# Depthwise convolution of the conformer layer: channel tiles shared out anew among the engines, the strip copies routed through DRAM, and the event timetable retuned

A Trainium2 kernel in Tile, reviewed for correctness before it was run.

## The reference

~~~python
import math
import jax, jax.numpy as jnp
from jax import lax
import numpy as np
D_MODEL = 1024
BATCH = 1
SEQ = 256
DEPTH = 4
CHUNK = 64
N_MIXERS = 3
N_RET = (DEPTH + 2) // 3
N_CONV = (DEPTH + 1) // 3
N_SB = DEPTH // 3
RET_HEADS = 4
RET_DK = D_MODEL // RET_HEADS
RET_DV = 2 * D_MODEL // RET_HEADS
ROPE_BASE = 10000.0
CONV_WIDTH = 31
SB_HEADS = 16
SB_DH = D_MODEL // SB_HEADS
SB_BLOCK = 128
D_FF = 4 * D_MODEL
EPS = 1e-6
kernel_name = "hybrid_ret_conv_stickbreak_trunk"
def rms_norm(x, w):
    xf = x.astype(jnp.float32)
    y = xf * lax.rsqrt(jnp.mean(xf * xf, axis=-1, keepdims=True) + EPS)
    return (y * w.astype(jnp.float32)).astype(x.dtype)
def layer_norm(x, w, b):
    xf = x.astype(jnp.float32)
    mu = jnp.mean(xf, axis=-1, keepdims=True)
    var = jnp.mean(jnp.square(xf - mu), axis=-1, keepdims=True)
    y = (xf - mu) * lax.rsqrt(var + EPS)
    return y * w.astype(jnp.float32) + b.astype(jnp.float32)
def apply_rotary(t, seq_len):
    half = t.shape[-1] // 2
    inv_freq = ROPE_BASE ** (-jnp.arange(half, dtype=jnp.float32) / half)
    ang = jnp.arange(seq_len, dtype=jnp.float32)[:, None] * inv_freq[None, :]
    cos = jnp.cos(ang)[:, None, :]
    sin = jnp.sin(ang)[:, None, :]
    t1, t2 = t[..., :half], t[..., half:]
    return jnp.concatenate([t1 * cos - t2 * sin, t1 * sin + t2 * cos], axis=-1)
def retention_chunkwise(q, k, v):
    b, s, h, _ = q.shape
    n = s // CHUNK
    def to_chunks(t):
        return t.reshape(b, n, CHUNK, h, -1).transpose(1, 0, 3, 2, 4)
    log_g = jnp.log(1.0 - jnp.exp2(-5.0 - jnp.arange(h, dtype=jnp.float32)))
    idx = jnp.arange(CHUNK, dtype=jnp.float32)
    intra_decay = jnp.exp(log_g[:, None, None] * jnp.abs(idx[:, None] - idx[None, :]))
    q_decay = jnp.exp(log_g[:, None] * (idx + 1.0))[..., None]
    k_decay = jnp.exp(log_g[:, None] * (CHUNK - 1.0 - idx))[..., None]
    chunk_decay = jnp.exp(log_g * CHUNK)[:, None, None]
    def step(state, inp):
        qc, kc, vc = inp
        scores = jnp.einsum('bhcd,bhsd->bhcs', qc, kc) * intra_decay
        out = (jnp.einsum('bhcs,bhse->bhce', scores, vc)
               + jnp.einsum('bhcd,bhde->bhce', qc * q_decay, state))
        state = state * chunk_decay + jnp.einsum('bhsd,bhse->bhde', kc * k_decay, vc)
        return state, out
    state0 = jnp.zeros((b, h, q.shape[-1], v.shape[-1]), jnp.float32)
    _, out = lax.scan(step, state0, (to_chunks(q), to_chunks(k), to_chunks(v)))
    return out.transpose(1, 0, 3, 2, 4).reshape(b, s, h, -1)
def retention_mixer(xn, w_in, q_gain, k_gain, gn_w, gn_b, w_out):
    b, s, _ = xn.shape
    proj = xn @ w_in
    q, k, v, g = jnp.split(proj, [D_MODEL, 2 * D_MODEL, 4 * D_MODEL], axis=-1)
    q = rms_norm(q.reshape(b, s, RET_HEADS, RET_DK), q_gain).astype(jnp.float32)
    k = rms_norm(k.reshape(b, s, RET_HEADS, RET_DK), k_gain).astype(jnp.float32)
    v = v.reshape(b, s, RET_HEADS, RET_DV).astype(jnp.float32)
    q = apply_rotary(q, s)
    k = apply_rotary(k, s) * (RET_DK ** -0.5)
    y = retention_chunkwise(q, k, v)
    mu = jnp.mean(y, axis=-1, keepdims=True)
    var = jnp.mean(jnp.square(y - mu), axis=-1, keepdims=True)
    y = (y - mu) * lax.rsqrt(var + EPS)
    y = y * gn_w.astype(jnp.float32).reshape(RET_HEADS, RET_DV) + gn_b.astype(jnp.float32).reshape(RET_HEADS, RET_DV)
    y = y.reshape(b, s, 2 * D_MODEL).astype(xn.dtype)
    return (jax.nn.silu(g) * y) @ w_out
def conformer_conv_mixer(xn, pw1_w, pw1_b, dw_w, dw_b, ln_w, ln_b, pw2_w, pw2_b):
    h = xn @ pw1_w + pw1_b
    a, gate = jnp.split(h, 2, axis=-1)
    h = a * jax.nn.sigmoid(gate)
    h = lax.conv_general_dilated(
        h, dw_w[:, None, :].astype(h.dtype), window_strides=(1,),
        padding=[(CONV_WIDTH - 1, 0)],
        dimension_numbers=('NWC', 'WIO', 'NWC'),
        feature_group_count=D_MODEL) + dw_b
    h = layer_norm(h, ln_w, ln_b)
    h = jax.nn.silu(h).astype(xn.dtype)
    return h @ pw2_w + pw2_b
def stick_breaking_mixer(xn, w_in, q_gain, k_gain, w_out):
    b, s, _ = xn.shape
    proj = xn @ w_in
    q, k, v = jnp.split(proj, 3, axis=-1)
    q = rms_norm(q.reshape(b, s, SB_HEADS, SB_DH), q_gain).astype(jnp.float32).transpose(0, 2, 1, 3)
    k = rms_norm(k.reshape(b, s, SB_HEADS, SB_DH), k_gain).astype(jnp.float32).transpose(0, 2, 1, 3)
    v = v.reshape(b, s, SB_HEADS, SB_DH).astype(jnp.float32).transpose(0, 2, 1, 3)
    scale = SB_DH ** -0.5
    outs = []
    for b0 in range(0, s, SB_BLOCK):
        kend = b0 + SB_BLOCK
        z = jnp.einsum('bhqd,bhkd->bhqk', q[:, :, b0:kend], k[:, :, :kend]) * scale
        t_idx = b0 + jnp.arange(SB_BLOCK)
        s_idx = jnp.arange(kend)
        mask = s_idx[None, :] < t_idx[:, None]
        log_1mb = jnp.where(mask, jax.nn.log_sigmoid(-z), 0.0)
        log_w = jax.nn.log_sigmoid(z) + lax.cumsum(log_1mb, axis=3, reverse=True) - log_1mb
        a = jnp.where(mask, jnp.exp(log_w), 0.0)
        outs.append(jnp.einsum('bhqk,bhkd->bhqd', a, v[:, :, :kend]))
    y = jnp.concatenate(outs, axis=2).transpose(0, 2, 1, 3).reshape(b, s, D_MODEL).astype(xn.dtype)
    return y @ w_out
def squared_relu_mlp(xn, w1, w2):
    h = jax.nn.relu(xn @ w1)
    return (h * h) @ w2
def setup_inputs(seed: int = 0) -> dict:
    key = jax.random.key(seed)
    ks = iter(jax.random.split(key, 32))
    f32 = jnp.float32
    def nrm(shape, scale):
        return jax.random.normal(next(ks), shape, f32) * scale
    def gain(shape):
        return 1.0 + 0.02 * jax.random.normal(next(ks), shape, f32)
    D = D_MODEL
    return {
        "x": jax.random.normal(next(ks), (BATCH, SEQ, D), f32),
        "norm_mix": gain((DEPTH, D)),
        "norm_ffn": gain((DEPTH, D)),
        "ret_w_in": nrm((N_RET, D, 6 * D), D ** -0.5),
        "ret_q_norm": gain((N_RET, RET_DK)),
        "ret_k_norm": gain((N_RET, RET_DK)),
        "ret_gn_w": gain((N_RET, 2 * D)),
        "ret_gn_b": nrm((N_RET, 2 * D), 0.01),
        "ret_w_out": nrm((N_RET, 2 * D, D), (2 * D) ** -0.5),
        "conv_pw1_w": nrm((N_CONV, D, 2 * D), D ** -0.5),
        "conv_pw1_b": nrm((N_CONV, 2 * D), 0.01),
        "conv_dw_w": nrm((N_CONV, CONV_WIDTH, D), CONV_WIDTH ** -0.5),
        "conv_dw_b": nrm((N_CONV, D), 0.01),
        "conv_ln_w": gain((N_CONV, D)),
        "conv_ln_b": nrm((N_CONV, D), 0.01),
        "conv_pw2_w": nrm((N_CONV, D, D), D ** -0.5),
        "conv_pw2_b": nrm((N_CONV, D), 0.01),
        "sb_w_in": nrm((N_SB, D, 3 * D), D ** -0.5),
        "sb_q_norm": gain((N_SB, SB_DH)),
        "sb_k_norm": gain((N_SB, SB_DH)),
        "sb_w_out": nrm((N_SB, D, D), D ** -0.5),
        "ffn_w1": nrm((DEPTH, D, D_FF), D ** -0.5),
        "ffn_w2": nrm((DEPTH, D_FF, D), D_FF ** -0.5),
        "final_norm": gain((D,)),
    }
def reference(x, norm_mix, norm_ffn,
              ret_w_in, ret_q_norm, ret_k_norm, ret_gn_w, ret_gn_b, ret_w_out,
              conv_pw1_w, conv_pw1_b, conv_dw_w, conv_dw_b, conv_ln_w, conv_ln_b, conv_pw2_w, conv_pw2_b,
              sb_w_in, sb_q_norm, sb_k_norm, sb_w_out,
              ffn_w1, ffn_w2, final_norm):
    for i in range(DEPTH):
        kind = i % N_MIXERS
        j = i // N_MIXERS
        h = rms_norm(x, norm_mix[i])
        if kind == 0:
            m = retention_mixer(h, ret_w_in[j], ret_q_norm[j], ret_k_norm[j],
                                ret_gn_w[j], ret_gn_b[j], ret_w_out[j])
        elif kind == 1:
            m = conformer_conv_mixer(h, conv_pw1_w[j], conv_pw1_b[j], conv_dw_w[j], conv_dw_b[j],
                                     conv_ln_w[j], conv_ln_b[j], conv_pw2_w[j], conv_pw2_b[j])
        else:
            m = stick_breaking_mixer(h, sb_w_in[j], sb_q_norm[j], sb_k_norm[j], sb_w_out[j])
        x = x + m
        x = x + squared_relu_mlp(rms_norm(x, norm_ffn[i]), ffn_w1[i], ffn_w2[i])
    return rms_norm(x, final_norm)
_drawn_inputs = setup_inputs
def setup_inputs(seed=0):
    import zlib
    import numpy as np
    out = dict(_drawn_inputs(seed))
    spreads = {}
    factors = {'ret_q_norm': 3.941,
     'ret_k_norm': 3.81,
     'ret_gn_w': 3.886,
     'ret_gn_b': 7.832,
     'conv_pw1_b': 8.0,
     'conv_dw_b': 5.859,
     'conv_ln_w': 5.426,
     'conv_ln_b': 8.0,
     'conv_pw2_b': 7.444,
     'sb_q_norm': 28.374,
     'sb_k_norm': 27.884,
     'final_norm': 8.431}
    for name, (base, spread) in spreads.items():
        noise = np.random.default_rng([zlib.crc32(name.encode()), seed]).standard_normal(out[name].shape)
        drawn = base * np.exp(spread * noise) if base else spread * noise
        out[name] = __import__('jax').numpy.asarray(drawn.astype(out[name].dtype))
    for name, factor in factors.items():
        out[name] = (out[name] * factor).astype(out[name].dtype)
    return out
~~~

## The kernel before

This version passed the check below.

Parts that the change does not touch are left out, as marked.

~~~python
import numpy as np
from contextlib import ExitStack
import concourse.bass as bass
import concourse.tile as tile
from concourse import mybir
from concourse._compat import with_exitstack
F32 = mybir.dt.float32
F32R = mybir.dt.float32r
I32 = mybir.dt.int32
AF = mybir.ActivationFunctionType
ALU = mybir.AluOpType
AX = mybir.AxisListType
P = 128
D = 1024
S = 256
DFF = 4096
DEPTH = 4
NM = 3
RH = 4
DK = 256
DV = 512
CH = 64
CW = 31
SH = 16
DH = 64
EPS = 1e-6
DST = 6
SB_ORDER = (
    "p00 p01 r p02 p03 p10 n0 p11 p12 p13 t0 p20 n1 l0 s0 p21 w02 p22 p23 n2 w00 t1 p30 l1 p31 p32 s1"
    " w01 w12 p33 w10 t2 w11 v00 n3 l2 s2 v01 w22 v02 v03 t3 w20 v10 l3 v11 s3 w32 w21 v12 v13 w31 w30"
    " m0 m1",
    "m2 m3",
)
TP = dict(
    po1=5.8, po1s=0.82, dv0=15.2, dv0s=1.05, sum1=38.7, sha=43.0, shb=45.2, shc=52.0, dv3=48.2, dv3s=0.48,
    pe=44.0, pes=3.5, sq1=52.5, fi0=49.0,
)
PET = (2, 4, 5, 6, 7)
DVT = (0, 1, 3)
NG = 8
HW = S + NG - 1
RAWW = 8 * HW
MANUAL = {mybir.EngineType.DVE, mybir.EngineType.PE, mybir.EngineType.Pool, mybir.EngineType.Activation}
NEG = -1e30
def _b_pair(name, l, c0, nkb):
    return [(name, l, "b", kb, c0) for kb in range(nkb)]
def _plan():
    u = []
    for i in range(DEPTH):
        kind, j = i % NM, i // NM
        if kind == 0:
            for h in range(RH):
                u += _b_pair("ret_w_in", j, h * DK, 2)
                u += _b_pair("ret_w_in", j, D + h * DK, 2)
            for h in range(RH):
                u += [("ret_w_in", j, "a", kb, 2 * D + h * DV) for kb in range(4)]
            for h in range(RH):
                for p in range(2):
                    u += _b_pair("ret_w_in", j, 4 * D + h * DV + p * 256, 2)
            for g in range(2):
                for kb in range(4):
                    for p in range(2):
                        u += [("ret_w_out", j, "b", kb, (2 * g + p) * 256)]
        elif kind == 1:
            for p in range(4):
                u += _b_pair("conv_pw1_w", j, D + p * 256, 2)
                u += _b_pair("conv_pw1_w", j, p * 256, 2)
            for kb in range(2):
                for p in range(4):
                    u += [("conv_pw2_w", j, "b", kb, p * 256)]
        else:
            for b in range(4):
# ... lines 73 to 83 left out
PLAN = _plan()
NUNIT = len(PLAN)
UPC = 2
NCHUNK = NUNIT // UPC
def _pack_weights(inp):
    out = np.empty((NCHUNK, P, UPC * 1024), np.float32)
    for n, (name, l, kind, kb, c0) in enumerate(PLAN):
        w = inp[name][l]
        nk, nc_ = (4, 256) if kind == "b" else (2, 512)
# ... lines 93 to 100 left out
def _param_cols():
# ... lines 102 to 114 left out
    add("pw1b", 16)
    add("dww", len(DVT) * CW)
    add("dwp", len(PET) * NG * 4)
    add("dwb", 8)
    add("lnw", 8)
# ... lines 120 to 125 left out
PCOL, NPCOL = _param_cols()
NP0 = 2 * DEPTH * 8
def _pack_params(inp):
# ... lines 129 to 141 left out
    dw = inp["conv_dw_w"][0]
    for i, t in enumerate(DVT):
        out[:, PCOL["dww"] + i * CW : PCOL["dww"] + (i + 1) * CW] = dw[:, t * P : (t + 1) * P].T
    for i, t in enumerate(PET):
        for g in range(NG):
            for s in range(4):
                if g + s:
                    v = dw[g + NG * s - 1, t * P : (t + 1) * P].reshape(4, 32).T
                    o = PCOL["dwp"] + (i * NG + g) * 4
                    out[32 * s : 32 * s + 32, o : o + 4] = v
    put("dwb", inp["conv_dw_b"][0])
# ... lines 153 to 169 left out
CCOL, NCCOL = _const_cols()
def _consts():
# ... lines 172 to 180 left out
    put("id32", np.tile(np.eye(32), (4, 1)))
    put("sel", (r[:, None] // 32 == np.arange(4)[None, :]) / 32)
    put("sc", np.tile(np.array([[1 / 1024, 1 / 512, 1 / 256, 1 / 128]]), (P, 1)))
    half = DK // 2
    inv = np.float32(10000.0) ** (-np.arange(half, dtype=np.float32) / np.float32(half))
    ang = (np.arange(S, dtype=np.float32)[None, :] * inv[:, None].astype(np.float32)).astype(np.float32)
    put("cos", np.cos(ang.astype(np.float64)))
    put("sin", np.sin(ang.astype(np.float64)))
    t = np.arange(S)
    key, tok = t[:, None], t[None, :]
    same = key // CH == tok // CH
    for h in range(RH):
        lg = np.log(1.0 - 2.0 ** (-5.0 - h))
        m = np.where(same, np.exp(lg * np.abs(tok - key)), np.where(key < tok, np.exp(lg * (tok - key)), 0.0))
        out[:, CCOL["D"] + h * 384 : CCOL["D"] + h * 384 + 256] = m[:P]
        out[:, CCOL["D"] + h * 384 + 256 : CCOL["D"] + (h + 1) * 384] = m[P:, P:]
    return out
def v3(ap, a, b):
    return ap.rearrange("p (a b) -> p a b", a=a, b=b)
class Trunk:
    def __init__(self, ctx, tc, xT, w, prm, cst, out):
        self.tc, self.nc = tc, tc.nc
        self.w_d, self.out_d, self.x_d = w, out, xT
        pool = lambda name, bufs, **k: ctx.enter_context(tc.tile_pool(name=name, bufs=bufs, **k))
        self.cp = pool("cp", 1)
        self.raw = pool("raw", 3)
        self.wp = pool("wp", 5)
        self.zp = pool("zp", 1)
        self.big = pool("big", 36)
        self.t2 = pool("t2", 10)
        self.colp = pool("colp", 3)
        self.bc = pool("bc", 2)
        self.prp = pool("prp", 3)
        self.acc_p = pool("acc", 4, space=bass.MemoryType.PSUM)
        self.mis_p = pool("mis", 4, space=bass.MemoryType.PSUM)
        self.n = 0
        self.un = 0
        self.rawt = None
        nc = self.nc
        self.prm0 = self.cp.tile([P, NP0], F32, name="prm0", tag="prm0")
        self.prm = self.cp.tile([P, NPCOL - NP0], F32, name="prm", tag="prm")
        self.cst = self.cp.tile([P, NCCOL], F32, name="cst", tag="cst")
        self.rawt = self.raw.tile([P, RAWW], F32, name="raw0", tag="raw")
        self.ones = self.cp.tile([P, 512], mybir.dt.bfloat16, name="ones", tag="ones")
        nc.gpsimd.memset(self.ones, 1.0)
        self.warm(9)
        self.x = []
        for p in range(4):
            t = self.cp.tile([P, 512], F32, name=f"x{p}", tag=f"x{p}")
            nc.sync.dma_start(t, xT[:, p * 512 : (p + 1) * 512])
            self.x.append(t)
            if p == 0:
                nc.sync.dma_start(self.prm0, prm[:, :NP0])
            s = slice(p * 512, (p + 1) * 512)
            nc.sync.dma_start(self.rawt[:, s], w[0][:, s])
        self.raw1 = self.raw.tile([P, RAWW], F32, name="raw1", tag="raw")
        for o in range(0, UPC * 1024, 1024):
            nc.sync.dma_start(self.raw1[:, o : o + 1024], w[1][:, o : o + 1024])
        n = CCOL["D"]
        nc.sync.dma_start(self.cst[:, :n], cst[:, :n])
        nc.sync.dma_start(self.prm, prm[:, NP0:])
        self.cst_d = cst
        self.id = self.c("id", P)
    def warm(self, n):
        ps = self.mis()
        for _ in range(n):
            self.tc.keep_in_program_order(
                self.nc.tensor.matmul(ps, self.ones[:, :P], self.ones, start=True, stop=True, skip_group_check=True)
            )
    def nm(self, s):
        self.n += 1
        return f"{s}_{self.n}"
# ... lines 253 to 259 left out
    def acc(self):
        return self.acc_p.tile([P, 512], F32, name=self.nm("acc"), tag="acc")
    def mis(self):
        return self.mis_p.tile([P, 512], F32, name=self.nm("mis"), tag="mis")
    def bigt(self, dt=F32):
        return self.big.tile([P, 512], dt, name=self.nm("big"), tag="big")
    def tmp(self, n=512, dt=F32):
        return self.t2.tile([P, 512], dt, name=self.nm("t2"), tag="t2")[:, :n]
    def col(self, n, tag):
        return self.colp.tile([P, n], F32, name=self.nm(tag), tag=tag)
    def unit(self, key):
# ... lines 271 to 273 left out
        if o == 0 and self.un:
            self.rawt = self.raw1
            if self.un > UPC:
                self.rawt = self.raw.tile([P, RAWW], F32, name=self.nm("raw"), tag="raw")
                n = 1024 if self.un < 4 * UPC else UPC * 1024
                for o in range(0, UPC * 1024, n):
                    nc.sync.dma_start(self.rawt[:, o : o + n], self.w_d[self.un // UPC][:, o : o + n])
            i = self.un // UPC - DST
            if 0 <= i < RH:
                n = CCOL["D"] + i * 384
                self.tc.keep_in_program_order(nc.sync.dma_start(self.cst[:, n : n + 384], self.cst_d[:, n : n + 384]))
        o = self.un % UPC
        src = self.rawt[:, o * 1024 : (o + 1) * 1024]
        hi = self.wp.tile([P, 1024], F32R, name=self.nm("wh"), tag="wh")
        lo = self.wp.tile([P, 1024], F32R, name=self.nm("wl"), tag="wl")
# ... lines 289 to 297 left out
    def split(self, src, eng="act"):
        nc = self.nc
        o = self.bigt(F32R)
        (nc.scalar.copy if eng == "act" else nc.vector.tensor_copy)(o[:, :S], src)
        nc.vector.tensor_sub(o[:, S:], src, o[:, :S])
# ... lines 303 to 320 left out
    def bcast(self, cols, tag, bufs=2):
        nc = self.nc
        ps = self.mis()
        for t in range(2):
            nc.tensor.matmul(
                ps[:, t * P : (t + 1) * P], cols[:, t : t + 1].to_broadcast([P, P]), self.id, start=True, stop=True
            )
        b = self.bc.tile([P, S], F32, name=self.nm(tag), tag=tag, bufs=bufs)
# ... lines 329 to 335 left out
    def norm_pair(self, p, wkey, wo, sq=True):
        nc = self.nc
        x = self.x[p]
        if wkey is not None:
            for j in range(2):
                s = slice(j * S, (j + 1) * S)
                wc = self.p(wkey, wo + 2 * p + j)
                z = self.zp.tile([P, 512], F32R, name=self.nm("z"), tag=f"z{2 * p + j}")
# ... lines 344 to 350 left out
    def norm_sq(self, p):
# ... lines 352 to 356 left out
        else:
            a = self.tmp()
            (nc.vector if p == 3 and self.quick else nc.gpsimd).tensor_add(a, self.sq, q)
            self.sq = a
    def norm_r(self, halves=True):
        nc = self.nc
        sq, n = self.sq, 2
        if halves:
            sq, n = self.tmp(S), 1
            nc.gpsimd.tensor_add(sq, self.sq[:, :S], self.sq[:, S:])
        ps = self.mis()
        for t in range(2):
            for j in range(n):
# ... lines 370 to 372 left out
        self.r = self.rsqrt(m, 2, "r")
        self.r2 = self.col(2, "r2")
        nc.vector.tensor_mul(self.r2, self.r, self.r)
    def zs(self, k):
        return self.z[k]
    def mm_b(self, ps, w, acts, k0, first, last, before=None):
        nc = self.nc
        wh, wl = v3(w[0], 4, 256), v3(w[1], 4, 256)
        for kk in range(4):
            if before is not None:
# ... lines 383 to 394 left out
    def mm_n(self, ps, w, acts, k0, first, last, ms):
        nc = self.nc
        wh, wl = v3(w[0], 4, 256), v3(w[1], 4, 256)
        kw = dict(skip_group_check=True)
        for kk in range(4):
# ... lines 400 to 406 left out
    def mm_w(self, ps, w, acts, k0, first, last):
        nc = self.nc
        wh, wl = v3(w[0], 4, 256), v3(w[1], 4, 256)
        kw = dict(skip_group_check=True)
        for kk in range(4):
# ... lines 412 to 416 left out
    def pair_b(self, name, l, c0, acts, nkb=2):
        ps = self.acc()
        for kb in range(nkb):
            w = self.unit((name, l, "b", kb, c0))
            self.mm_b(ps, w, acts, kb * 4, kb == 0, kb == nkb - 1)
        return ps
    def pair_w(self, name, l, c0, acts, nkb=2):
        nc = self.nc
        ps = [self.acc(), self.acc()]
        for kb in range(nkb):
            w = self.unit((name, l, "b", kb, c0))
# ... lines 428 to 434 left out
    def res_pairs(self, name, l, acts, nkb, group, evac, before=None):
        for g in range(4 // group):
            ps = [self.acc() for _ in range(group)]
            for kb in range(nkb):
                if before is not None:
# ... lines 440 to 519 left out
    def final_last(self, i, acts):
# ... lines 521 to 528 left out
        for m in range(2):
# ... lines 530 to 533 left out
            if m:
# ... lines 535 to 541 left out
                self.final_sum(q, 1)
                self.rows = [self.acc(), self.acc()]
                self.turn(2, self.fxw[2])
                self.turn(3, xw, (0,))
# ... lines 546 to 549 left out
    def final(self):
# ... lines 551 to 558 left out
        for h in range(2):
            for t in range(2):
                r = self.rows[t] if h else self.rows0[t]
                o = self.tmp() if h else r
                if t:
                    nc.scalar.activation(out=o, in_=r, func=AF.Copy, scale=y[:, t : t + 1])
                else:
                    nc.vector.tensor_scalar(out=o, in0=r, scalar1=y[:, t : t + 1], scalar2=None, op0=ALU.mult)
                (nc.scalar if t else nc.sync).dma_start(self.out_d[t * P : (t + 1) * P, h * 512 : (h + 1) * 512], o)
    def retention(self, j, nxt):
        nc = self.nc
# ... lines 570 to 574 left out
        for h in range(RH):
            for isk in range(2):
# ... lines 577 to 585 left out
                if not isk:
                    sst.append(self.bigt())
                nc.gpsimd.tensor_add(sst[h][:, isk * S : (isk + 1) * S], sq[:, :S], sq[:, S:])
                if ssq is None:
# ... lines 590 to 593 left out
                    rb = self.bcast(self.r, "rb")
                    ssq = self.mis()
                mc, ms = self.tmp(), self.tmp()
                nc.vector.tensor_mul(v3(mc, 2, S), v3(g, 2, S), cosb)
                nc.vector.tensor_mul(v3(ms, 2, S), v3(g, 2, S), sinb)
                o = self.bigt()
                nc.vector.tensor_sub(o[:, :S], mc[:, :S], ms[:, S:])
                nc.vector.tensor_add(o[:, S:], ms[:, :S], mc[:, S:])
                (k if isk else q).append(o)
        sr, sm = self.mis(), self.tmp()
        for h in range(RH):
            nc.tensor.matmul(sr[32 * h : 32 * h + 32], self.c("o32", 32), sst[h], start=True, stop=True)
# ... lines 606 to 611 left out
        for t in range(2):
            nc.vector.tensor_scalar(
                out=m[:, t * 8 : t * 8 + 8], in0=ssq[:, t * 8 : t * 8 + 8],
                scalar1=self.r2[:, t : t + 1], scalar2=EPS, op0=ALU.mult, op1=ALU.add,
            )
        rs = self.rsqrt(m, 16, "qk")
        fq, ck, fq2 = self.col(8, "fq"), self.col(8, "ck"), self.col(8, "fq2")
        for t in range(2):
# ... lines 620 to 623 left out
            nc.vector.tensor_scalar(
                out=ck[:, t * 4 : t * 4 + 4], in0=rs[:, t * 8 + 4 : t * 8 + 8],
                scalar1=self.r2[:, t : t + 1], scalar2=DK ** -0.5, op0=ALU.mult, op1=ALU.mult,
            )
        nc.vector.tensor_mul(fq2, fq, fq)
        v, A = [], []
        for h in range(RH):
            pv = [self.acc(), self.acc()]
            for kb in range(4):
                w = self.unit(("ret_w_in", j, "a", kb, 2 * D + h * DV))
                self.mm_a(pv, w, kb)
            vt = []
            for t in range(2):
                raw, sm = self.tmp(), self.col(1, "vs")
                nc.scalar.activation(out=raw, in_=pv[t], func=AF.Copy, accum_out=sm)
                mu = self.col(1, "vm")
                nc.vector.tensor_scalar(out=mu, in0=sm, scalar1=1.0 / DV, scalar2=None, op0=ALU.mult)
                if t:
                    o = self.bigt()
                    nc.vector.tensor_scalar(out=o, in0=raw, scalar1=mu[:, 0:1], scalar2=None, op0=ALU.subtract)
                    vt.append(o)
                else:
                    nc.vector.tensor_scalar(out=raw, in0=raw, scalar1=mu[:, 0:1], scalar2=None, op0=ALU.subtract)
                    vh, vl = self.bigt(F32R), self.bigt(F32R)
                    nc.scalar.copy(vh, raw)
                    nc.vector.tensor_sub(vl, raw, vh)
                    vt += [vh, vl]
            v.append(vt)
            ps = self.mis()
            for e in range(2):
                s = e * S
                nc.tensor.matmul(ps[:, :S], k[h][:, s : s + P], q[h][:, s : s + S], start=e == 0, stop=e == 1)
            for e in range(2):
# ... lines 657 to 659 left out
                )
            a = self.tmp(S), self.bigt()[:, :P]
            for t, (c0, c1) in enumerate(((0, S), (S, S + P))):
                nc.vector.scalar_tensor_tensor(
                    out=a[t], in0=ps[:, c0:c1], scalar=ck[:, t * 4 + h : t * 4 + h + 1],
# ... lines 665 to 668 left out
        for h in range(RH):
            yb = [self.mis(), self.mis()]
            for d in range(4):
                o = yb[d // 2][:, (d % 2) * S : (d % 2 + 1) * S]
# ... lines 673 to 687 left out
            nc.gpsimd.tensor_add(sh, ss[:, :S], ss[:, S:])
            vr = self.mis()
            for t in range(2):
                self.colsum(vr[:, t : t + 1], sh[:, t * P : (t + 1) * P], self.sc(512))
            m = self.col(2, "vm2")
            fh = v3(fq, 2, 4)[:, :, h]
            nc.vector.tensor_mul(m, vr[:, :2], v3(fq2, 2, 4)[:, :, h])
            nc.vector.tensor_scalar(out=m, in0=m, scalar1=EPS, scalar2=None, op0=ALU.add)
            rs = self.rsqrt(m, 2, "v")
            G = self.col(2, "G")
            nc.vector.tensor_mul(G, rs, fh)
            sg = []
            for p in range(2):
                ps = self.pair_b("ret_w_in", j, 4 * D + h * DV + p * 256, self.zs)
                t = self.tmp()
                nc.vector.tensor_mul(v3(t, 2, S), v3(ps, 2, S), self.b2(rb))
                s = self.bigt()
                nc.scalar.activation(out=s, in_=t, func=AF.Silu)
                sg.append(s)
                if p == 0:
                    Gb = self.bcast(G, "Gb")
            for e in range(2):
                u = self.tmp()
                nc.vector.tensor_mul(v3(u, 2, S), v3(yb[e], 2, S), self.b2(Gb))
                a = self.tmp()
                for f in range(2):
# ... lines 714 to 738 left out
            self.norm_pair(p, *nxt)
        self.res_pairs(name, l, acts, nkb, group, evac, before)
    def mm_a(self, ps, w, kb):
        nc = self.nc
        wh, wl = v3(w[0], 2, 512), v3(w[1], 2, 512)
        for kk in range(2):
            k = kb * 2 + kk
            z = self.zs(k)
            zh, zl = z[:, :S], z[:, S:]
            for t in range(2):
                s = slice(t * P, (t + 1) * P)
                nc.tensor.matmul(ps[t], zh[:, s], wh[:, kk], start=k == 0, stop=False, skip_group_check=True)
                nc.tensor.matmul(ps[t], zh[:, s], wl[:, kk], start=False, stop=False, skip_group_check=True)
                nc.tensor.matmul(ps[t], zl[:, s], wh[:, kk], start=False, stop=k == 7, skip_group_check=True)
    def conv(self, j, nxt):
        nc = self.nc
        self.table("sigmoid_and_others")
        hc = []
        rb = None
        strip, h4 = {}, {}
        for i, d in enumerate(PET):
            strip[d] = []
            for b in range(NG // 4):
                o = self.bigt()
                nc.gpsimd.tensor_mul(
                    v3(o, 16, 32), self.c("id32", 32).unsqueeze(1).to_broadcast([P, 16, 32]),
                    self.p("dwp", (i * NG + b * 4) * 4, 16).unsqueeze(2).to_broadcast([P, 16, 32]),
                )
                strip[d].append(o)
        def spread(d):
            i = PET.index(d)
            if i % 2 == 0:
                h4["t"] = self.raw.tile([P, RAWW], F32, name=self.nm("raw"), tag="raw")
            h4[d] = h4["t"][:, i % 2 * 4 * HW : (i % 2 + 1) * 4 * HW]
            for s in range(4):
                for j in range(4):
                    nc.sync.dma_start(
                        h4[d][32 * s : 32 * s + 32, j * HW : (j + 1) * HW],
                        hc[d][32 * j : 32 * j + 32, NG * s : NG * s + HW],
                    )
        def gate_in(p, pg):
            u, sg = self.tmp(), self.tmp()
            nc.vector.tensor_mul(v3(u, 2, S), v3(pg, 2, S), self.b2(rb))
            for f in range(2):
                s = slice(f * S, (f + 1) * S)
                nc.scalar.activation(out=sg[:, s], in_=u[:, s], func=AF.Sigmoid, bias=self.p("pw1b", 8 + 2 * p + f))
            return sg
        def glu(p, pa, sg):
            va = self.tmp()
            nc.vector.tensor_mul(v3(va, 2, S), v3(pa, 2, S), self.b2(rb))
            for f in range(2):
                s = slice(f * S, (f + 1) * S)
                o = self.bigt()
                nc.gpsimd.memset(o[:, :CW], 0.0)
                nc.vector.scalar_tensor_tensor(
                    out=o[:, CW : CW + S], in0=va[:, s], scalar=self.p("pw1b", 2 * p + f), in1=sg[:, s],
                    op0=ALU.add, op1=ALU.mult,
                )
                hc.append(o)
                if 2 * p + f in PET:
                    spread(2 * p + f)
        with self.tc.manual_schedule(engines={mybir.EngineType.PE, mybir.EngineType.DVE}):
            w = [self.unit(("conv_pw1_w", j, "b", kb, c)) for c in (D, 0) for kb in range(2)]
            pg, pa = self.acc(), self.acc()
            self.mm_b(pg, w[0], self.zs, 0, True, False)
            self.mm_b(pg, w[1], self.zs, 4, False, True, lambda kk: self.norm_r(False) if kk == 3 else None)
            self.mm_b(pa, w[2], self.zs, 0, True, False)
            rb = self.bcast(self.r, "rb")
            sg = gate_in(0, pg)
            self.mm_b(pa, w[3], self.zs, 4, False, True)
            glu(0, pa, sg)
        for p in range(1, 4):
            pg = self.pair_b("conv_pw1_w", j, D + p * 256, self.zs)
            pa = self.pair_b("conv_pw1_w", j, p * 256, self.zs)
            glu(p, pa, gate_in(p, pg))
        self.table("silu_and_others")
        tap = lambda t, w: hc[t][:, w + 1 : w + 1 + S]
        wc = lambda t, w: self.p("dww", DVT.index(t) * CW + w)
        db = lambda t: self.p("dwb", t)
        kw = dict(skip_group_check=True)
        cc = [self.bigt() for _ in range(8)]
        halves = lambda t: (t()[:, :S], t()[:, :S])
        r0, r1, r3 = halves(self.mis), halves(self.bigt), halves(self.acc)
        pb, pbs = {}, [self.acc() for _ in range(3)]
        for i, d in enumerate(PET):
            pb[d] = pbs[i // 2][:, (i % 2) * S : (i % 2 + 1) * S]
        def tap_dve(t, w, a, first=False, bias=False):
            if bias:
                nc.vector.tensor_scalar(
                    out=a, in0=tap(t, w), scalar1=wc(t, w), scalar2=db(t), op0=ALU.mult, op1=ALU.add
                )
            elif first:
                nc.vector.tensor_scalar(out=a, in0=tap(t, w), scalar1=wc(t, w), scalar2=None, op0=ALU.mult)
            else:
                nc.vector.scalar_tensor_tensor(out=a, in0=tap(t, w), scalar=wc(t, w), in1=a, op0=ALU.mult, op1=ALU.add)
        def tap_pool(t, w, a, first=False, bias=False):
            pr = a if first else self.prp.tile([P, S], F32, name=self.nm("pr"), tag="pr")
            if bias:
                nc.scalar.activation(out=pr, in_=tap(t, w), func=AF.Identity, scale=wc(t, w), bias=db(t))
            else:
                nc.scalar.activation(out=pr, in_=tap(t, w), func=AF.Copy, scale=wc(t, w))
            if not first:
                nc.gpsimd.tensor_add(a, a, pr)
        def taps_pe(d, g):
            for j in range(4):
                nc.tensor.matmul(
                    pb[d][32 * j : 32 * j + 32], strip[d][g // 4][:, ((g % 4) * 4 + j) * 32 : ((g % 4) * 4 + j + 1) * 32],
                    h4[d][:, j * HW + g : j * HW + g + S], start=g == 0, stop=g == NG - 1, **kw,
                )
        L = {"n": 0}
        def square(d):
            nc.scalar.activation(out=cc[d][:, S:], in_=cc[d][:, :S], func=AF.Square)
        def stats(d):
            n = L["n"]
            L["n"] += 1
            o = 32 * (n % 4)
            nc.tensor.matmul(L["st"][o : o + 32], self.c("o32", 32), cc[d], start=n < 4, stop=n > 3, **kw)
        def sum_1():
            nc.gpsimd.tensor_add(cc[1][:, :S], r1[0], r1[1])
        def shift_a():
            L["ps"] = self.mis()
            for t in range(2):
                self.colsum(L["ps"][:, t : t + 1], cc[1][:, t * P : (t + 1) * P], self.sc(128))
        def shift_b():
            s0 = self.col(2, "lns")
            nc.vector.tensor_copy(s0, L["ps"][:, :2])
            L["s"] = self.bcast(s0, "Gb")
            L["st"] = self.mis()
        def shift_c():
            nc.gpsimd.tensor_sub(cc[1][:, :S], cc[1][:, :S], L["s"])
        def fin(d, a, b):
            c = cc[d][:, :S]
            nc.vector.tensor_sub(c, a, L["s"])
            nc.vector.tensor_add(c, c, b)
        def fin_pe(d, o):
            nc.vector.scalar_tensor_tensor(
                out=cc[d][:, :S], in0=o, scalar=db(d), in1=L["s"], op0=ALU.add, op1=ALU.subtract
            )
        ev = []
        at = lambda t, f, *a: ev.append((t, len(ev), f, a))
        for w in range(CW):
            at(TP["po1"] + TP["po1s"] * w, tap_pool, 1, w, r1[w % 2], w < 2, w == 0)
            at(TP["dv0"] + TP["dv0s"] * w, tap_dve, 0, w, r0[w % 2], w < 2, w == 0)
            at(TP["dv3"] + TP["dv3s"] * w, tap_dve, 3, w, r3[w % 2], w < 2, w == 0)
        for i, d in enumerate(PET):
            t0 = TP["pe"] + TP["pes"] * i
            for g in range(NG):
                at(t0 + 0.43 * g, taps_pe, d, g)
            at(t0 + 3.9, fin_pe, d, pb[d])
            at(t0 + 4.0, square, d)
        at(TP["sum1"], sum_1)
        at(TP["sha"], shift_a)
        at(TP["shb"], shift_b)
        at(TP["shc"], shift_c)
        at(TP["sq1"], square, 1)
        at(TP["fi0"], fin, 0, *r0)
        at(TP["fi0"] + 0.5, square, 0)
        t3 = TP["dv3"] + TP["dv3s"] * CW
        at(t3, fin, 3, *r3)
        at(t3 + 0.1, square, 3)
        t0 = TP["pe"] + TP["pes"] * 4 - 0.04
        for i, d in enumerate((0, 1, 2, 4)):
            at(t0 + 0.001 * i, stats, d)
        t0 = max(t3 + 0.2, TP["pe"] + TP["pes"] * 4 + 4.1)
        for i, d in enumerate((5, 6, 7, 3)):
            at(t0 + 0.001 * i, stats, d)
        with self.tc.manual_schedule(engines=MANUAL):
            for _, _, f, a in sorted(ev, key=lambda x: x[:2]):
                f(*a)
        sm, st = self.tmp(), self.mis()
        nc.scalar.copy(sm, L["st"])
        for t in range(2):
            for e in range(2):
                i = t * 2 + e
                self.colsum(st[:, i : i + 1], sm[:, e * S + t * P : e * S + (t + 1) * P], self.sc(128))
        sv = self.col(4, "lnv")
        nc.vector.tensor_copy(sv, st[:, :4])
        mean, msq = v3(sv, 2, 2)[:, :, 0], v3(sv, 2, 2)[:, :, 1]
        mc, m2, m = self.col(2, "lnc"), self.col(2, "lnm2"), self.col(2, "lnm")
        nc.vector.tensor_copy(mc, mean)
        self.warm(2)
        mb = self.bcast(mc, "lnb", 1)
        self.warm(2)
        nc.vector.tensor_mul(m2, mean, mean)
        nc.vector.scalar_tensor_tensor(out=m, in0=msq, scalar=EPS, in1=m2, op0=ALU.add, op1=ALU.subtract)
        rs = self.rsqrt(m, 2, "v")
        for d in range(8):
            nc.gpsimd.tensor_sub(cc[d][:, :S], cc[d][:, :S], mb)
        rsb = self.bcast(rs, "lnr", 1)
        self.warm(9)
        y = []
        for p in range(4):
            for f in range(2):
                d = 2 * p + f
                u, yp = self.tmp(S), self.tmp(S)
# ... lines 934 to 937 left out
    def stick(self, j, nxt):
# ... lines 939 to 941 left out
        Ur, m1r, idr, negr = (self.cp.tile([P, P], F32R, name=f"{k}r", tag=f"{k}r") for k in ("U", "m1", "id", "neg"))
        for t, key in ((Ur, "U"), (m1r, "m1"), (idr, "id"), (negr, "neg")):
            nc.vector.tensor_copy(t, self.c(key, P))
        G = {}
        def proj(b, kb):
            if kb == 0:
                G["p", b] = self.acc(), self.acc()
            w = self.unit(("sb_w_in", j, "qk", kb, b * 256))
            self.mm_a(G["p", b], w, kb)
        def rnorm():
            self.norm_r(False)
            G["r64"], G["rr"] = self.col(2, "r64"), self.col(4, "rr")
            nc.vector.tensor_scalar(out=G["r64"], in0=self.r2, scalar1=1.0 / DH, scalar2=None, op0=ALU.mult)
            rr = v3(G["rr"], 2, 2)
            nc.vector.tensor_scalar(out=rr[:, :, 0], in0=self.r, scalar1=DH ** -0.5, scalar2=None, op0=ALU.mult)
            nc.vector.tensor_copy(rr[:, :, 1], self.r)
        def norm(b):
            pss = G["p", b]
            m = self.col(16, "qkm")
            for t in range(2):
                sq = self.tmp()
                nc.scalar.activation(out=sq, in_=pss[t], func=AF.Square)
                ss = self.col(8, f"sbs{t}")
                nc.vector.tensor_reduce(out=ss, in_=v3(sq, 8, DH), op=ALU.add, axis=AX.X)
                nc.vector.tensor_scalar(
                    out=m[:, t * 8 : t * 8 + 8], in0=ss, scalar1=G["r64"][:, t : t + 1], scalar2=EPS,
# ... lines 968 to 970 left out
            f = self.col(16, "sbf")
            nc.vector.tensor_mul(v3(f, 4, 4), v3(rs, 4, 4), G["rr"].unsqueeze(2).to_broadcast([P, 4, 4]))
            for t in range(2):
                sc = self.tmp()
                nc.vector.tensor_mul(
                    v3(sc, 8, DH), v3(pss[t], 8, DH), f[:, t * 8 : t * 8 + 8].unsqueeze(2).to_broadcast([P, 8, DH])
                )
                G["sc", b, t] = sc
        def trans(b):
            for isk in range(2):
                pt = self.mis()
                for pr in range(2):
                    for t in range(2):
# ... lines 984 to 987 left out
                if isk:
                    G["k", b] = self.bigt()
                    nc.scalar.activation(out=G["k", b], in_=pt, func=AF.Copy, scale=self.p("sk"))
                else:
                    G["q", b] = self.bigt(), self.bigt()
                    for e, g in enumerate(("sqe", "sqo")):
                        nc.scalar.activation(out=G["q", b][e], in_=pt, func=AF.Copy, scale=self.p(g))
        def logits(b):
            z2, z0, z1 = self.mis(), self.mis(), self.mis()
            zb = G["z", b] = [z0, z1, z2]
            kT, qT = G["k", b], G["q", b]
            for h in range(4):
# ... lines 1000 to 1003 left out
                )
            nc.tensor.matmul(v3(zb[2], 4, P), idr, negr.unsqueeze(1).to_broadcast([P, 4, P]), start=False, stop=True, **kw)
            for pr in range(2):
                for e in range(2):
# ... lines 1008 to 1011 left out
                nc.tensor.matmul(
                    v3(zb[pr], 2, S)[:, :, :P], idr, negr.unsqueeze(1).to_broadcast([P, 2, P]),
                    start=False, stop=True, **kw,
                )
        def soft(b):
            zb = G["z", b]
            for i in (2, 0, 1):
# ... lines 1019 to 1021 left out
                nc.scalar.activation(out=ln, in_=ex, func=AF.Ln, bias=1.0)
                nc.vector.scalar_tensor_tensor(out=l, in0=zb[i], scalar=0.0, in1=ln, op0=ALU.max, op1=ALU.add)
                lh, ll = self.bigt(F32R), self.bigt(F32R)
                nc.vector.tensor_copy(lh, l)
                nc.vector.tensor_sub(ll, l, lh)
                G["l", b, i] = lh, ll
        def weights(b, i):
# ... lines 1029 to 1031 left out
            if i < 2:
                o = v3(zb[i], 2, S)[:, :, P:]
                for x in G["l", b, 2]:
                    nc.tensor.matmul(o, m1r, v3(x[:, i * S : (i + 1) * S], 2, P), start=False, stop=True, **kw)
            G["A", b, i] = self.bigt()
            nc.scalar.activation(out=G["A", b, i], in_=zb[i], func=AF.Exp)
        def values(cb, kb):
            if kb == 0:
                G["pv", cb] = self.acc(), self.acc()
            pv = G["pv", cb]
            w = self.unit(("sb_w_in", j, "a", kb, 2 * D + cb * 512))
            self.mm_a(pv, w, kb)
            if kb == 3:
                for t in range(2):
                    G["v", cb, t] = self.bigt()
                    nc.scalar.activation(out=G["v", cb, t], in_=pv[t], func=AF.Copy, scale=self.r[:, t : t + 1])
        def mix(b):
            A = [G["A", b, i] for i in range(3)]
            yb = self.mis()
            for h in range(4):
                pr, e = divmod(h, 2)
                hd = b * 4 + h
                vs = slice((hd % 8) * DH, (hd % 8 + 1) * DH)
                o = yb[e * DH : (e + 1) * DH, pr * S : (pr + 1) * S]
                nc.tensor.matmul(
                    o, G["v", hd // 8, 0][:, vs], A[pr][:, e * S : (e + 1) * S], start=True, stop=False, **kw
                )
                nc.tensor.matmul(
                    o[:, P:], G["v", hd // 8, 1][:, vs], A[2][:, h * P : (h + 1) * P], start=False, stop=True, **kw
                )
            G["y"] += [self.split(yb[:, :S]), self.split(yb[:, S:])]
# ... lines 1063 to 1075 left out
    def run(self):
        self.epsc = self.cp.tile([P, 1], F32, name="epsc", tag="epsc")
# ... lines 1078 to 1089 left out
@with_exitstack
def trunk_kernel(ctx: ExitStack, tc: tile.TileContext, *args):
    Trunk(ctx, tc, *args).run()
def kernel(**inputs):
# ... lines 1094 to 1104 left out
    args = [
        nc.dram_tensor(n, a.shape, mybir.dt.from_np(a.dtype), kind="ExternalInput").ap() for n, a in arrays.items()
    ]
    args.append(nc.dram_tensor("out_0", (S, D), F32, kind="ExternalOutput").ap())
    with tile.TileContext(nc, schedule_with_timeline_sim=True) as tc:
        trunk_kernel(tc, *args)
    r = _run(nc, [arrays], core_ids=[0])
# ... lines 1112 to 1114 left out
~~~

## The change

The change takes channel tile 2 off the tensor engine and gives its 31 taps to the scalar and Pool engines, right after those of tile 1. The tensor engine then handles only tiles 4 to 7, in two pairs. The shifted copies that those tiles need are built by writing each pair of gated tiles to a DRAM scratch tile and reading it back with four large strided DMAs in place of 32 small ones. The event times in `TP` and the layer-norm statistics order are adjusted to the shorter tensor-engine phase.

~~~diff
--- before.py
+++ after.py
@@ -31,15 +31,16 @@
     " m0 m1",
     "m2 m3",
 )
 TP = dict(
-    po1=5.8, po1s=0.82, dv0=15.2, dv0s=1.05, sum1=38.7, sha=43.0, shb=45.2, shc=52.0, dv3=48.2, dv3s=0.48,
-    pe=44.0, pes=3.5, sq1=52.5, fi0=49.0,
+    po1=5.8, po1s=0.82, dv0=15.2, dv0s=1.05, sum1=31.3, po2=31.4, sha=43.0, shb=45.2, shc=56.0, dv3=48.2, dv3s=0.48,
+    pe=44.0, pes=3.5, sq1=56.5, fi0=49.0,
 )
-PET = (2, 4, 5, 6, 7)
-DVT = (0, 1, 3)
+PET = (4, 5, 6, 7)
+DVT = (0, 1, 2, 3)
 NG = 8
 HW = S + NG - 1
+HL = S + CW
 RAWW = 8 * HW
 MANUAL = {mybir.EngineType.DVE, mybir.EngineType.PE, mybir.EngineType.Pool, mybir.EngineType.Activation}
 NEG = -1e30
 def _b_pair(name, l, c0, nkb):
@@ -210,8 +211,9 @@
         self.t2 = pool("t2", 10)
         self.colp = pool("colp", 3)
         self.bc = pool("bc", 2)
         self.prp = pool("prp", 3)
+        self.dram = pool("dram", 2, space=bass.MemoryType.DRAM)
         self.acc_p = pool("acc", 4, space=bass.MemoryType.PSUM)
         self.mis_p = pool("mis", 4, space=bass.MemoryType.PSUM)
         self.n = 0
         self.un = 0
@@ -765,18 +767,19 @@
                     self.p("dwp", (i * NG + b * 4) * 4, 16).unsqueeze(2).to_broadcast([P, 16, 32]),
                 )
                 strip[d].append(o)
         def spread(d):
-            i = PET.index(d)
-            if i % 2 == 0:
-                h4["t"] = self.raw.tile([P, RAWW], F32, name=self.nm("raw"), tag="raw")
-            h4[d] = h4["t"][:, i % 2 * 4 * HW : (i % 2 + 1) * 4 * HW]
+            rows = self.dram.tile([2, 4, 32, HL], F32, name=self.nm("hd"), tag="hd")
+            for i in range(2):
+                nc.sync.dma_start(rows[i].rearrange("j c u -> (j c) u"), hc[d + i][:, :HL])
+            t = self.raw.tile([P, RAWW], F32, name=self.nm("raw"), tag="raw")
             for s in range(4):
-                for j in range(4):
-                    nc.sync.dma_start(
-                        h4[d][32 * s : 32 * s + 32, j * HW : (j + 1) * HW],
-                        hc[d][32 * j : 32 * j + 32, NG * s : NG * s + HW],
-                    )
+                nc.sync.dma_start(
+                    v3(t[32 * s : 32 * s + 32], 8, HW),
+                    rows.rearrange("i j c u -> c (i j) u")[:, :, NG * s : NG * s + HW],
+                )
+            for i in range(2):
+                h4[d + i] = t[:, i * 4 * HW : (i + 1) * 4 * HW]
         def gate_in(p, pg):
             u, sg = self.tmp(), self.tmp()
             nc.vector.tensor_mul(v3(u, 2, S), v3(pg, 2, S), self.b2(rb))
             for f in range(2):
@@ -794,10 +797,10 @@
                     out=o[:, CW : CW + S], in0=va[:, s], scalar=self.p("pw1b", 2 * p + f), in1=sg[:, s],
                     op0=ALU.add, op1=ALU.mult,
                 )
                 hc.append(o)
-                if 2 * p + f in PET:
-                    spread(2 * p + f)
+            if 2 * p in PET:
+                spread(2 * p)
         with self.tc.manual_schedule(engines={mybir.EngineType.PE, mybir.EngineType.DVE}):
             w = [self.unit(("conv_pw1_w", j, "b", kb, c)) for c in (D, 0) for kb in range(2)]
             pg, pa = self.acc(), self.acc()
             self.mm_b(pg, w[0], self.zs, 0, True, False)
@@ -817,10 +820,10 @@
         db = lambda t: self.p("dwb", t)
         kw = dict(skip_group_check=True)
         cc = [self.bigt() for _ in range(8)]
         halves = lambda t: (t()[:, :S], t()[:, :S])
-        r0, r1, r3 = halves(self.mis), halves(self.bigt), halves(self.acc)
-        pb, pbs = {}, [self.acc() for _ in range(3)]
+        r0, r1, r2, r3 = halves(self.mis), halves(self.bigt), halves(self.bigt), halves(self.acc)
+        pb, pbs = {}, [self.acc() for _ in range(2)]
         for i, d in enumerate(PET):
             pb[d] = pbs[i // 2][:, (i % 2) * S : (i % 2 + 1) * S]
         def tap_dve(t, w, a, first=False, bias=False):
             if bias:
@@ -877,8 +880,9 @@
         ev = []
         at = lambda t, f, *a: ev.append((t, len(ev), f, a))
         for w in range(CW):
             at(TP["po1"] + TP["po1s"] * w, tap_pool, 1, w, r1[w % 2], w < 2, w == 0)
+            at(TP["po2"] + TP["po1s"] * w, tap_pool, 2, w, r2[w % 2], w < 2, w == 0)
             at(TP["dv0"] + TP["dv0s"] * w, tap_dve, 0, w, r0[w % 2], w < 2, w == 0)
             at(TP["dv3"] + TP["dv3s"] * w, tap_dve, 3, w, r3[w % 2], w < 2, w == 0)
         for i, d in enumerate(PET):
             t0 = TP["pe"] + TP["pes"] * i
@@ -895,13 +899,16 @@
         at(TP["fi0"] + 0.5, square, 0)
         t3 = TP["dv3"] + TP["dv3s"] * CW
         at(t3, fin, 3, *r3)
         at(t3 + 0.1, square, 3)
-        t0 = TP["pe"] + TP["pes"] * 4 - 0.04
-        for i, d in enumerate((0, 1, 2, 4)):
+        t2 = TP["po2"] + TP["po1s"] * CW
+        at(t2, fin, 2, *r2)
+        at(t2 + 0.1, square, 2)
+        t0 = TP["pe"] + TP["pes"] * 3 - 0.04
+        for i, d in enumerate((0, 1, 4, 5)):
             at(t0 + 0.001 * i, stats, d)
-        t0 = max(t3 + 0.2, TP["pe"] + TP["pes"] * 4 + 4.1)
-        for i, d in enumerate((5, 6, 7, 3)):
+        t0 = max(t3, t2, TP["pe"] + TP["pes"] * 3 + 3.9) + 0.2
+        for i, d in enumerate((6, 7, 2, 3)):
             at(t0 + 0.001 * i, stats, d)
         with self.tc.manual_schedule(engines=MANUAL):
             for _, _, f, a in sorted(ev, key=lambda x: x[:2]):
                 f(*a)
~~~

## The check

The check is the build for the chip, then a run in the instruction-level simulator with its race detector on. The run must end, and the outputs must be finite and agree with the reference within bounds. The ways it can end:

A. it passes
B. a data race: two accesses to the same memory (SBUF, PSUM or DRAM) that nothing orders, a PSUM bank conflict among them
C. a semaphore race: a wait that different increments can meet, or an increment or clear that is not ordered with a wait and can change what the wait sees
D. deadlock or hang: instructions wait on each other for ever, whether the build finds the cycle, the simulator stops, or the run times out
E. NaN or inf turns up in an output or on the way
F. wrong values: finite, but they differ from the reference by more than the check allows
G. a read of memory that was never written or still holds another tile's data, or an access out of bounds
H. the build refuses the kernel: no space, an operand or instruction that the hardware rules do not allow, or a check of the builder such as low-precision accumulation
I. the chip stops the program with an error

## The review, before the run

**Event order (least trusted).** Events are sorted by time and called in that order: `for _, _, f, a in sorted(ev, ...)`. The times therefore set the program order from which Tile derives dependencies. A consumer that sorts before its producer does not wait for it. Every producer and consumer pair needs its numbers checked.

- `sum_1` is at 31.3, and the last tile 1 tap is at 5.8 + 0.82·30 = 30.4. Safe.
- `shift_a` is at 43, `shift_b` at 45.2, and `fin(0)` and `square(0)` at 49.0 and 49.5. Safe.
- Tensor-engine tiles: `fin_pe` runs at 47.9, 51.4, 54.9 and 58.4, with each square 0.1 later.
- Tile 2: the last tap is at 31.4 + 0.82·30 = 56.0, `fin` at 56.82 and the square at 56.92. Safe.
- Tile 3: `fin` at 63.08 and the square at 63.18.
- Second statistics group (6, 7, 2, 3): max(63.08, 56.82, 58.4) + 0.2 = 63.28. Safe.
- First statistics group (0, 1, 4, 5): `TP["pe"] + TP["pes"] * 3 - 0.04` = 54.46. Tiles 0, 4 and 5 are squared by 49.5, 48.0 and 51.5.
- Tile 1 is not ready. `shift_c` is now at `shc=56.0` and `square(1)` at `sq1=56.5`, while `stats(1)` is called at 54.461.

In the old version the first group ran at 44 + 14 − 0.04 = 57.96, with `shc` at 52.0 and `sq1` at 52.5, so the order held. The change moved the group 3.5 earlier and the two producers 4 later, and they crossed.

`stats` passes the whole tile `cc[d]`, all 512 columns, as the moving operand. When `stats(1)` is traced, only `cc[1][:, :S]` has been written, by `sum_1`. Columns 256 to 511 get their first write from `square(1)`, which is called later.

Tile can only add a write-after-read edge from the matmul to the square. The tensor engine thus reads half a tile with no writer, in a `big` slot that is either never written or still marked with an earlier tile's bytes. The simulator refuses such a read. Even if the read were allowed, the left half is unshifted and the layer-norm sums would be wrong.

**DRAM bounce.** `rows` is [2,4,32,287], and `hc` columns 0–30 (memset) and 31–286 (glu) are all written before `hc[d + i][:, :HL]` is read. In the read-back, `(i j)` merges with the single stride 32·287. The last window ends at 24 + 263 = 287, in bounds. Destination blocks are 8·263 = 2104 = `RAWW`. Partition 32s+c, block i·4+j matches the old layout. The store and the load are ordered through the pool tile. There are two `hd` tiles, and neither reuses the other's bytes.

**Slots.**
- `raw`: the copies hold two slots where they held three, leaving one for weights.
- `big`: strips 8, `hc` 8, `cc` 8, r1 and r2 4, in all 28 of 36, the same as before.
- `acc`: r3 2 plus `pbs` 2, in all 4 of 4.
- `mis`: r0's two banks are read for the last time at 49, before `L["st"]` is first written.

No slot cycle is seen.

**Parameters.** `dww` grows by 31 columns and `dwp` shrinks by 32. Both follow `len(DVT)` and `len(PET)` in the packer and in the readers. `DVT.index(2)` is valid for `wc`.

**PSUM groups.** `stats` uses `o = 32 * (n % 4)` with start for n<4 and stop for n>3. The PSUM page of the Trainium skill scopes the clear to a bank and a 32-partition quadrant, so the four groups in one bank stay apart. The order (0,1,4,5),(6,7,2,3) still pairs two tiles per quadrant.

**Numerics.** Tile 2 uses the same bias and tap arithmetic as tile 1.

Chances: A 4, B 2, C 1, D 3, E 4, F 5, G 77, H 3, I 1.
Forecast: G

## The result

The version read memory that it had not written, or went out of bounds.

~~~text
RuntimeError: Attempt to read data for sbuf tensor big_852_4799 (id: 754) accessed memory that's potentially conflicting with
  - big_557_2927 (line 267, id: 494)
~~~

## The repair

A later version passed the same check. Against the failing version:

~~~diff
--- before.py
+++ after.py
@@ -26,20 +26,20 @@
 EPS = 1e-6
 DST = 6
 SB_ORDER = (
     "p00 p01 r p02 p03 p10 n0 p11 p12 p13 t0 p20 n1 l0 s0 p21 w02 p22 p23 n2 w00 t1 p30 l1 p31 p32 s1"
     " w01 w12 p33 w10 t2 w11 v00 n3 l2 s2 v01 w22 v02 v03 t3 w20 v10 l3 v11 s3 w32 w21 v12 v13 w31 w30"
     " m0 m1",
     "m2 m3",
 )
 TP = dict(
-    po1=5.8, po1s=0.82, dv0=15.2, dv0s=1.05, sum1=31.3, po2=31.4, sha=43.0, shb=45.2, shc=56.0, dv3=48.2, dv3s=0.48,
-    pe=44.0, pes=3.5, sq1=56.5, fi0=49.0,
+    po1=5.8, po1s=0.82, dv0=15.2, dv0s=1.05, sum1=31.3, po2=31.4, sha=43.0, shb=45.2, shc=47.0, dv3=48.2, dv3s=0.48,
+    pe=44.0, pes=3.5, sq1=48.0, fi0=49.0,
 )
 PET = (4, 5, 6, 7)
 DVT = (0, 1, 2, 3)
 NG = 8
 HW = S + NG - 1
 HL = S + CW
 RAWW = 8 * HW
 MANUAL = {mybir.EngineType.DVE, mybir.EngineType.PE, mybir.EngineType.Pool, mybir.EngineType.Activation}
 NEG = -1e30
~~~

## Why

The convolution's events are gathered as `(time, ...)` tuples and called by `for _, _, f, a in sorted(ev, key=lambda x: x[:2])`. The times in `TP` are therefore the program order, and Tile takes its dependencies from that order. A consumer called before its producer does not wait for it.

Before the change, the first statistics group began at `TP["pe"] + TP["pes"] * 4 - 0.04` = 44 + 14 − 0.04 = 57.96. Tile 1 came second in that group, at 57.961. Its producers, `shift_c` at 52.0 and `square(1)` at 52.5, came earlier.

The change moved both sides. With four tensor-engine tiles the group starts at `TP["pe"] + TP["pes"] * 3 - 0.04` = 54.46, so `stats(1)` is called at 54.461. Meanwhile `shc=56.0` and `sq1=56.5` put `shift_c` and `square(1)` after it.

`stats` feeds the whole tile to the matmul: `self.c("o32", 32), cc[d], start=n < 4`. At that point the only write to `cc[1]` is `sum_1` at 31.3, which fills `cc[1][:, :S]`. The right half, 256 columns, is first written by `square(1)`.

`cc[1]` comes from `bigt`, one of 36 rotating slots, and it took its slot at `sum_1`. The unwritten half of that slot can still carry the bytes of the slot's earlier holder. The message has this form: a read of one `big` tile meets memory that conflicts with another `big` tile. The line 267 it gives for the older tile is, counted in the changed file, the `self.big.tile` line in `bigt`.

The repair changes two numbers, `shc=47.0` and `sq1=48.0`. The order becomes:
- `shift_a` at 43.0 sums the unshifted tile 1.
- `shift_b` at 45.2 makes the broadcast shift.
- `shift_c` at 47.0 subtracts it.
- `square(1)` at 48.0 fills the right half.
- `stats(1)` at 54.461 reads both halves.

With the first group left at 54.46, both numbers are needed, by the code. Moving `sq1` alone would give every column a writer, but the square and the statistics would then use the left half before the shift, while later steps use the shifted one. That would trade the refused read for wrong sums. Moving `shc` alone would leave `square(1)` at 56.5, still after the read. Neither half-repair was run.

This is a cure: the producers now stand before the consumer and the matmul depends on them. The repair leaves the DRAM scratch tile, the merged read-back, the parameter columns and the new tile 2 events as they were, and that version passed, so none of them caused this failure.

Moving the first group after 56.5 would also restore the order (not run).

The name `big_852_4799` fits `cc[1]` by number: counted through the kernel's `nm` calls, the second tile of `cc` gets 852. The event arithmetic and the repair touching only tile 1's two times agree with that. What the earlier tile `big_557_2927` held is not shown.

## On a chip

By the code, yes: the matmul would sum leftover bytes as tile 1's squares and the unshifted left half as its values, and the layer-norm mean and variance would come out wrong. Tile has no reason to hold the matmul back, since the shift and the square follow it in program order. No chip run is shown, so this rests on the code alone.

## The review in hindsight

The review was right, in both the letter and the cause. The deciding step was putting numbers on the producers and consumers of the event table. That gave `stats(1)` at 54.461 against `shc=56.0` and `sq1=56.5`. Working out the old order as well (57.96 against 52.0 and 52.5) showed that the change itself had made the two cross.

The second step was noticing that `stats` reads all 512 columns of `cc[d]`, while `sum_1` had written only `cc[1][:, :S]`. That turned an ordering slip into a refused read and settled G over F.

The review left open whether the slot was never written or still marked with an earlier tile's bytes. The message names an earlier tile, which is the second case.

## What to carry to other kernels

Where a table of times fixes the order in which instructions are written, the times are program order, and the dependencies that Tile finds make an instruction wait for earlier ones, not for later ones. After retuning such a table, compute every consumer's time and every producer's time with the new constants, including times derived from a count such as the number of tiles on an engine. Then check which columns the consumer reads: a tile written in halves by different events is complete only after the last of them.
